# A change to a kernel

A Trainium2 kernel in raw Bass. Each change is traced through the code before it is run; then its result is given, and at the end why.

## The inputs

From the reference program:

~~~python
D_MODEL = 1024
BATCH = 1
SEQ = 256
DEPTH = 2
HEAD_DIM = 64
A_HEADS = 8
B_HEADS = 4
C_HEADS = 4
A_WIDTH = A_HEADS * HEAD_DIM
B_WIDTH = B_HEADS * HEAD_DIM
C_WIDTH = C_HEADS * HEAD_DIM
MIX_WIDTH = A_WIDTH + B_WIDTH + C_WIDTH
MOBA_BLOCK = 256
MOBA_TOPK = 3
MOBA_QCHUNK = 128
RET_CHUNK = 256
MLSTM_CHUNK = 128
PAD_MULT = 256
CONV_K = 4
RMS_EPS = 1e-6
HEAD_NORM_EPS = 1e-5
ROPE_BASE = 10000.0
SPLIT_SIZES = [A_WIDTH] * 4 + [B_WIDTH] * 4 + [C_WIDTH] * 5 + [C_HEADS, C_HEADS]
N_IN = sum(SPLIT_SIZES)
CTX_LEN = 256
GRID_W = 64
NA_HEADS = 6
NA_WIN_H = 8
NA_WIN_W = 16
NA_QBLK_W = 16
NA_KBLK_W = NA_QBLK_W + NA_WIN_W
SW_HEADS = 6
SW_KV_HEADS = 2
SW_WINDOW = 128
SW_BLOCK = 128
CONV_DIM = 256
CONV_WIDTH = 31
D_FF = 2816
EPS = 1e-6
NEG_INF = -1e30
N_BRANCH = 3
N_MOD = 9
A_DIM = NA_HEADS * HEAD_DIM
B_Q_DIM = SW_HEADS * HEAD_DIM
B_KV_DIM = SW_KV_HEADS * HEAD_DIM
IN_DIM = 3 * A_DIM + B_Q_DIM + 2 * B_KV_DIM + 2 * CONV_DIM + N_BRANCH * D_MODEL
def setup_inputs(seed=0):
    out = dict(first_inputs(seed))
    for name, value in second_inputs(seed + 1).items():
        if name != "x":
            out[name + "_2"] = value
    return out
def setup_inputs(seed=0):
    import zlib
    import numpy as np
    out = dict(_drawn_inputs(seed))
    spreads = {}
    factors = {'conv_b': 4.732,
     'ret_norm_w': 5.351,
     'mlstm_norm_w': 6.667,
     'b_gate_2': 8.0,
     'na_rpb_2': 8.0,
     'sw_sink_2': 8.0,
     'conv_dw_b_2': 6.837,
     'conv_ln_g_2': 3.577,
     'conv_ln_b_2': 8.0}
    for name, (base, spread) in spreads.items():
        noise = np.random.default_rng([zlib.crc32(name.encode()), seed]).standard_normal(out[name].shape)
        drawn = base * np.exp(spread * noise) if base else spread * noise
        out[name] = __import__('jax').numpy.asarray(drawn.astype(out[name].dtype))
    for name, factor in factors.items():
        out[name] = (out[name] * factor).astype(out[name].dtype)
    return out
~~~

## The kernel

This version passes the check below. Parts that the changes do not touch are left out, as marked.

~~~python
import concourse.bass as bass
from concourse import mybir
DEPTH = 2
D = 1024
NR = 5
NS = 3
HELD = 3
PARTS = ((0, 6), (6, 8), (14, 8))
DENSE_BANKS = (0, 1, 2)
X_, C_ = 0, 1
NORMS = ((0, X_), (1, X_), (3, C_), (2, X_), (3, X_), (4, C_), (4, X_), (5, C_), (5, X_), (6, C_), (6, X_), (7, C_),
         (7, X_), (8, X_), (9, X_))
class Unit:
    def __init__(self, src, mode, buf, stage, kb, first, last):
        self.src, self.mode, self.buf, self.stage, self.kb = src, mode, buf, stage, kb
        self.first, self.last = first, last
        self.kt = src[3]
# ... lines 18 to 21 left out
class Tile:
    def __init__(self, kind, l, i, bank, before, c0, n):
        self.kind, self.l, self.i, self.bank, self.before, self.c0, self.n = kind, l, i, bank, before, c0, n
        self.halves = range(c0 // 256, (c0 + n + 255) // 256)
        self.cols = slice(c0, c0 + n)
def mix(**steps):
    out = []
    for name, n in steps.items():
        if name == "D":
            n *= 2
        out += [((2 * i + 1) / (2 * n), name) for i in range(n)]
# ... lines 33 to 39 stand in the diff
            bank = DENSE_BANKS[turn[0] % len(DENSE_BANKS)]
            turn[0] += 1
        T.append(Tile(kind, l, i, bank, in_bank.get(bank), c0, n))
        in_bank[bank] = len(T) - 1
        return len(T) - 1
    def unit(src, mode, buf, stage, kb=0, first=True, last=True):
        U.append(Unit(src, mode, buf, stage, kb, first, last))
        return len(U) - 1
# ... lines 48 to 52 left out
    def feat(w, l, c0, nt, kind, buf, stage, n, i0=0, halves=None):
        us = [(unit((w, l, 0, 8, ((c0 + 128 * i, c0 + 128 * i + 128),)), "f", buf, stage), kind, l, i0 + i) for i in range(nt)]
        if halves:
            passes(us, halves)
        else:
            for u in us:
                passes([u], ((0, n),))
    def tokm(w, l, cols, kts, kind, buf, stage, nq, banks=None):
        ts = [tile(kind, l, q, sum(b - a for a, b in cols), banks and banks[q]) for q in range(nq)]
        k = 0
# ... lines 63 to 70 stand in the diff
    for l in range(DEPTH):
        order += ["0"] + (NORM if l else ["S", "S", "N", "H", "H"] + NORM[1:])
        feat("w_in", l, 3072, 4, "cp", "H1", l, 256)
        tokm("w_in", l, ((3584, 3840), (4352, 4360)), (3, 3, 2), "vcg", "H1", l, 2)
        order += mix(D=7)
        if l == 0:
            order += ["K"]
        feat("w_in", l, 2048, 4, "pj", "H1", l, 256, 12)
        tokm("w_in", l, ((3840, 4096), (2560, 2816)), (2, 2, 2, 2), "cobv", "H1", l, 2)
        order += mix(D=8, M=8, E=5)
        feat("w_in", l, 2816, 2, "silu", "H1", l, 256, 16)
        order += mix(D=2, M=2, T=2)
# ... lines 83 to 95 stand in the diff
    BORDER = ["("]
    BORDER += ["D", "V", "N", "D", "N", "V"]
    BORDER += ["D", "H", "N", "N", "D", "S", "N", "V"]
    BORDER += ["D", "H", "N", "N", "D", "N", "V"]
    BORDER += ["D", "N", "N", "S", "N", "H", "D", "N"]
    BORDER += ["D", "N", "N", "S", "D", "V", "N", "N"]
    BORDER += ["D", "N", "V", "D", "N", "N"]
    BORDER += ["D", "V", "N", "D"] + [")"] + ["D"] * 4
    def ffn(f, l, name, n, w, before, after):
# ... lines 105 to 123 left out
        return mix(D=nd - before - after, E=w) if w else mix(D=nd - before - after)
    def mixer(l, last, norm):
# ... lines 126 to 154 left out
        nu = 6 if last else 7
# ... lines 156 to 196 left out
        S[e].closes = True
# ... lines 198 to 206 left out
    for name in order:
        if name in "()":
            by_hand = name == "("
        elif name in "01":
# ... lines 211 to 213 left out
        else:
            if name == "N":
                if norm % 10 == 0 and not by_hand:
                    until("V", n["D"] // 2)
# ... lines 218 to 221 left out
            if name == "D" and not by_hand:
                e = n["D"] // 2
                if n["D"] % 2:
                    until("H", due[e + 1])
                    until("V", e)
                else:
# ... lines 228 to 234 stand in the diff
    def inc(self, *name):
        self.n += 1
        self.value[name] = self.n
        return self.sem, 1
    def same(self, *name):
        self.value[name] = self.n
    def at(self, *name):
        if not self.sealed:
            return self.sem, 0
        return self.sem, self.value[name]
# ... lines 245 to 247 left out
    def wait_ge(self, sem, value):
        if value > self.had.get(sem.name, 0):
            self.e.wait_ge(sem, value)
            self.had[sem.name] = value
class Counting:
    def then_inc(self, *a):
        return self
# ... lines 255 to 257 left out
    scalar_tensor_tensor = tensor_reduce = reciprocal = bn_stats = bn_aggr = memset = dma_start = op
def program(nc, t, out):
    f32 = mybir.dt.float32
    f32r = mybir.dt.float32r
# ... lines 262 to 268 stand in the diff
    RAW = sb("RAW", [128, NR, 1024])
    WH = sb("WH", [128, NS, 1024], f32r)
    WL = sb("WL", [128, NS, 1024], f32r)
    CST = sb("CST", [128, 5 * 128 + 64])
    IDN, TRI, ROT, CAU, CAT = (CST[:, 128 * i:128 * i + 128] for i in range(5))
# ... lines 274 to 278 left out
    MR = sb("MR", [128, 2, 16])
    MOD = sb("MOD", [128, DEPTH, 9, 8, 2])
# ... lines 281 to 283 left out
    def at(name, off, shape, d=f32):
        return nc.alloc_sbuf_tensor_at(name, shape, d, offset=R0 + int(off * K))
# ... lines 286 to 295 left out
    FT = at("FT", 64, [128, 2, 512])
    CB = at("CB", 106, [128, 2, 1024])
    AR = at("AR", 114, [128, 2, 1024])
    JK = at("JK", 81.5, [128, 1024], mybir.dt.bfloat16)
    PJ = at("PJ", 16, [128, 24, 256])
    VA = at("VA", 40, [128, 2, 512])
    VB = at("VB", 44, [128, 2, 256])
    VC = at("VC", 46, [128, 2, 4, 66])
    CO = at("CO", 48.25, [128, 2, 256])
# ... lines 305 to 317 stand in the diff
    YT = at("YT", 92.5, [128, 512])
    HC = at("HC", 95.5, [128, 512])
    MA = at("MA", 97.5, [128, 192])
    NU1 = at("NU1", 98.25, [128, 264])
# ... lines 322 to 324 left out
    HN = at("HN", 105.25, [128, 2, 80])
# ... lines 326 to 328 left out
    QB = at("QB", 56, [128, 4, 512])
# ... lines 330 to 333 left out
    CV = at("CV", 108.5, [128, 2, 512])
# ... lines 335 to 346 left out
    PS = [nc.alloc_psum_tensor(f"PS{i}", [128, 512], f32) for i in range(8)]
# ... lines 348 to 351 left out
    pd, ad, vd, gd = (signal(f"dense_{e}") for e in ("pe", "act", "dve", "pool"))
    pn, an, vn, gn = (signal(f"norm_{e}") for e in ("pe", "act", "dve", "pool"))
    pm, am, vm, gm = (signal(f"mlstm_{e}") for e in ("pe", "act", "dve", "pool"))
    pr, ar, vr, gr = (signal(f"ret_{e}") for e in ("pe", "act", "dve", "pool"))
    pa, aa, va = (signal(f"att1_{e}") for e in ("pe", "act", "dve"))
# ... lines 357 to 364 left out
    d_cst, d_x2, d_cs2, d_one, d_rpb, d_bm, d_cb, d_out = (
# ... lines 366 to 373 left out
    def half(x, h):
        return x[64 * (h % 2):64 * (h % 2) + 64]
    def heads(x, w):
        return x.rearrange("p (h d) -> p h d", d=w)
    def slot(j):
        return j - max(j0 for j0, _ in PARTS if j0 <= j)
    SHIFT = {3: 0, 4: 3, 5: 6, 6: 0, 7: 3, 8: 6}
    IF = MA[:, 0:16].rearrange("p (a b) -> p a b", b=8)
    F_, I_ = IF[:, :, 4:8], IF[:, :, 0:4]
    m8 = lambda i: MA[:, 16 + 8 * i:24 + 8 * i].rearrange("p (a b) -> p a b", b=4)
    LS, T1, T2, BB, RR, UU, NU_, WI, EM, DN = (m8(i) for i in range(10))
# ... lines 385 to 390 stand in the diff
        return (2, 2) if x >= 2 else (0, 4)
    def tensor_program(e):
        q = Waits(e)
        def mm(o, l, r, start=True, stop=True):
            return e.matmul(o, l, r, start=start, stop=stop)
        def released(d):
# ... lines 397 to 402 stand in the diff
            if kind in ("vcg", "cp", "cobv", "pj", "va", "qa", "v2", "qb", "ua", "ub", "gt0", "gt1", "gt2"):
                q.wait_ge(*ad.at("ev", d))
            if kind not in ("cp", "cobv", "pj", "va", "qa", "v2", "qb", "ua", "ub", "gt0", "gt1", "gt2"):
                q.wait_ge(*vd.at("ev", d))
        def operand(un, k, halves):
            l, kk = un.stage, un.kb + k
            if un.buf == "H1":
                q.wait_ge(*vn.at("h", l, kk, 0))
                return H1H[:, kk, :], H1L[:, kk, :]
            if un.buf == "H":
# ... lines 413 to 419 left out
            if un.buf == "Y1":
                if kk < 4:
                    q.wait_ge(*va.at("y", l, kk))
                elif kk < 6:
                    q.wait_ge(*vr.at("y", l, kk - 4))
# ... lines 425 to 494 left out
        def mlstm():
            P = PS[3]
            for l in range(DEPTH):
# ... lines 498 to 564 left out
                for i in range(2):
                    q.wait_ge(*vm.at("hn", l))
                    if i:
                        q.wait_ge(*vm.at("yt", l, 0))
# ... lines 569 to 573 left out
        def retention():
            PO = PS[7]
            for l in range(DEPTH):
                for i in range(4):
                    P = PS[4 + i % 2]
                    q.wait_ge(*ad.at("pj", l, 12 + i))
                    if i >= 2:
                        q.wait_ge(*vr.at("rt", l, i - 2))
                    mm(P[:, 0:256], ROT, PJ[:, 12 + i, :]).then_inc(*pr.inc("ro", l, i))
                    yield
                for h in range(5):
                    if h < 4:
                        P = PS[4 + h % 2]
                        q.wait_ge(*vr.at("ro", l, 3))
                        if h >= 2:
                            q.wait_ge(*vr.at("sc", l, h - 2))
                        kk, qq = half(PJ, h)[:, 14 + h // 2, :], half(PJ, h)[:, 12 + h // 2, :]
                        mm(P[:, 0:256], kk[:, 0:128], qq[:, 0:256])
                        mm(P[:, 256:384], kk[:, 128:256], qq[:, 128:256]).then_inc(*pr.inc("sc", l, h))
                    if h > 0:
                        g = h - 1
                        q.wait_ge(*vr.at("sc", l, g))
# ... lines 596 to 598 left out
                        S = PR[:, g % 2, :]
                        mm(PO[:, 64 * g:64 * g + 64], S[:, 0:128], vv(0))
                        mm(PO[:, 256 + 64 * g:320 + 64 * g], S[:, 128:256], vv(0), True, False)
                        mm(PO[:, 256 + 64 * g:320 + 64 * g], S[:, 256:384], vv(1), False, True).then_inc(
# ... lines 603 to 606 left out
                for i in range(2):
                    P = PS[4 + i]
                    q.wait_ge(*vr.at("hn", l))
                    for x in range(2):
                        c = 256 * x + 128 * i
                        y = e.transpose(P[:, 128 * x:128 * x + 128], YT[:, c:c + 128], IDN)
# ... lines 613 to 664 stand in the diff
                jobs = jobs2(l)
                n = len(jobs)
                for br in range(2):
                    for i in range(n + 2):
                        if i < n:
                            p, x = jobs[i]
                            if i or br:
                                q.wait_ge(*ab.at("exp", l, *((br, i - 1, 1) if i else (0, n - 1, 1))))
# ... lines 673 to 682 left out
                            k0, kt = keys2(x)
# ... lines 684 to 688 left out
                        if 0 <= j < n:
                            for a in range(2):
                                q.wait_ge(*vb.at("n", l, br, j, a))
                                if j or br:
                                    q.wait_ge(*ab.at("pt", l, *((br, j - 1, a) if j else (0, n - 1, a))))
# ... lines 694 to 698 left out
                        if 0 <= j < n and jobs[j][1] % 2:
                            p, x = jobs[j]
                            k0, kt = keys2(x)
# ... lines 702 to 705 left out
                            for y in range(kt):
                                q.wait_ge(*ad.at("v2", l, k0 + y))
# ... lines 708 to 746 left out
        return dict(D=dense(), N=norm(), M=mlstm(), T=retention(), A=attention1(), B=attention2(), P=rope(), L=lnorm())
    def scalar_program(e):
        q = Waits(e)
        def af(o, i, f, scale=1.0, bias=0.0, acc=None):
            if acc is None:
                return e.activation(o, i, f, bias=bias, scale=scale)
            return e.activation(o, i, f, bias=bias, scale=scale, accum_out=acc)
# ... lines 754 to 771 left out
        def evictions():
            silu = [0]
            for e_ in S:
                un = U[e_.u]
                for d in e_.tiles if un.last else ():
# ... lines 777 to 838 left out
                    elif x.kind in ("gt0", "gt1", "gt2"):
# ... lines 840 to 844 left out
                        af(MG[:, i % 4, 0:n], P[:, 0:n], ACT.Tanh, scale=0.5,
                           bias=ST2[:, 216 + 8 * br + i:217 + 8 * br + i]).then_inc(*ad.inc("ev", d))
# ... lines 847 to 857 left out
        def norm():
            for j, s in NORMS:
# ... lines 860 to 874 left out
                for k in range(8):
# ... lines 876 to 881 left out
                    else:
                        q.wait_ge(*vw.at("mod", (j - 3) // 3, SHIFT[j]))
                        af(H[:, k, c], NT[:, k % 2, c], ACT.Identity,
                           bias=MOD[:, (j - 3) // 3, SHIFT[j], k, s:s + 1]).then_inc(*an.inc("h", j, k, s))
                    yield
        def mlstm():
            for l in range(DEPTH):
# ... lines 889 to 899 left out
                for c in range(2):
# ... lines 901 to 903 left out
                    q.wait_ge(*vm.at("nu", l, c))
                    if c:
                        q.wait_ge(*pm.at("tp", l, 0))
                    for h in range(4):
                        i = af(MI[:, 1, 128 * h:128 * h + 128], MJ[:, 0, 128 * h:128 * h + 128], ACT.Exp,
                               bias=NU_[:, c, h:h + 1])
                    i.then_inc(*am.inc("w", l, c))
                    q.wait_ge(*vm.at("mt", l, c))
                    af(EM[:, c, :], DN[:, c, :], ACT.Exp, scale=-1.0).then_inc(*am.inc("em", l, c))
                    if c:
                        q.wait_ge(*vm.at("wi0", l))
                        af(WI[:, c, :], WI[:, c, :], ACT.Exp).then_inc(*am.inc("wi", l))
# ... lines 916 to 918 left out
                    af(MI[:, 0, :], PS[3][:, :], ACT.Copy).then_inc(*am.inc("pt", l, c))
                    yield
                    yield
                    if c == 0:
                        q.wait_ge(*vm.at("ws0", l))
                        af(WS, WS, ACT.Exp).then_inc(*am.inc("ws", l))
# ... lines 925 to 931 left out
                for i in range(2):
                    q.wait_ge(*vm.at("yt", l, i))
                    af(YH1[:, 6 + i, :], TM1[:, i, 256:512], ACT.Copy).then_inc(*am.inc("yh", l, i))
                    yield
        def retention():
            for l in range(DEPTH):
                for _ in range(15):
                    yield
                for i in range(2):
                    q.wait_ge(*vr.at("yt", l, i))
# ... lines 942 to 971 stand in the diff
                jobs = jobs2(l)
                n = len(jobs)
                for br in range(2):
                    for i in range(n + 2):
                        j = i - 1
                        if 0 <= j < n:
                            x = jobs[j][1]
                            kt = keys2(x)[1]
                            c = slice(128 * (x % 2), 128 * (x % 2) + 128)
                            for a in range(2):
# ... lines 982 to 984 left out
                                af(PT2[:, a, 0:kt, c], heads(PS[6 + a][:, 0:128 * kt], 128), ACT.Copy).then_inc(
                                    *ab.inc("pt", l, br, j, a))
                        if i < n:
                            p, x = jobs[i]
                            nk = 128 * keys2(x)[1]
                            for a in range(2):
# ... lines 991 to 994 left out
                                af(P2[:, 2 * (i % 2) + a, 0:nk], PS[4 + a][:, 0:nk], ACT.Exp, bias=ST2[:, g:g + 1],
                                   acc=ST2[:, 64 + g:65 + g]).then_inc(*ab.inc("exp", l, br, i, a))
                                if br:
                                    y = 192 + 2 * i + a
                                    af(ST2[:, y:y + 1], vec("sink", 6 * l + p + 3 * a), ACT.Exp, bias=ST2[:, g:g + 1]).then_inc(
                                        *ab.inc("sink", l, i, a))
                        j = i - 2
                        if 0 <= j < n and jobs[j][1] % 2:
# ... lines 1003 to 1005 left out
                            af(YH2[:, 3 * br + p, c], PS[3][:, 0:256], ACT.Copy).then_inc(*ab.inc("yh", l, br, j))
                        yield
        def lnorm():
            for l in range(DEPTH):
                nt = 2 if l == DEPTH - 1 else 4
                for x in range(nt):
                    yield
                    yield
                    for i in range(2):
                        V = LT[:, 1, 256 + 128 * i:384 + 128 * i]
# ... lines 1016 to 1028 left out
    def vector_program(e):
        q = Waits(e)
        def tt(o, a, b, op):
            return e.tensor_tensor(out=o, in0=a, in1=b, op=op)
        def ts(o, a, s1, s2, op0, op1):
            if op1 is None:
                return e.tensor_scalar(o, a, s1, None, op0)
            return e.tensor_scalar(o, a, s1, s2, op0, op1)
        def stt(o, a, s, b, op0, op1, acc=None):
            if acc is None:
                return e.scalar_tensor_tensor(out=o, in0=a, scalar=s, in1=b, op0=op0, op1=op1)
            return e.scalar_tensor_tensor(out=o, in0=a, scalar=s, in1=b, op0=op0, op1=op1, accum_out=acc)
        def rmax(o, i, neg):
            return e.tensor_reduce(o, i, AX.X, ALU.max, negate=neg)
# ... lines 1043 to 1055 left out
        def evictions():
            silu = [0]
            for e_ in S:
                un = U[e_.u]
                for d in e_.tiles if un.last else ():
# ... lines 1061 to 1084 left out
                    elif x.kind == "ga":
                        f, F = un.stage - 3, FT[:, i % 2, x.cols]
# ... lines 1087 to 1090 left out
                    elif x.kind == "gb":
                        f, F = un.stage - 3, FT[:, i % 2, x.cols]
# ... lines 1093 to 1116 left out
                    elif x.kind == "ub":
                        V = UT[:, 2, 0:n]
# ... lines 1119 to 1194 left out
        def head_norm(x, sig, l, src, dst, ready):
            S, A, V, R = HN[:, x, 0:48], HN[:, x, 48:64], HN[:, x, 64:72], HN[:, x, 72:80]
# ... lines 1197 to 1217 left out
        def mlstm():
            P = PS[3]
            for l in range(DEPTH):
                for i in range(4):
                    A = PJ[:, 20 + i, :]
# ... lines 1223 to 1334 left out
                for i in range(2):
                    V = TM1[:, i, 256:512]
                    q.wait_ge(*pm.at("y", l, i))
                    q.wait_ge(*vd.at("pj", l, 18 + i))
                    q.wait_ge(*vm.at("nw", l))
                    stt(V, PJ[:, 18 + i, :], SM[:, 34 + i:35 + i], P[:, 0:256], ALU.mult, ALU.mult).then_inc(*vm.inc("yt", l, i))
                    q.wait_ge(*am.at("yh", l, i))
                    tt(YL1[:, 6 + i, :], V, YH1[:, 6 + i, :].bitcast(f32), ALU.subtract).then_inc(*vm.inc("y", l, i))
                    yield
        def retention():
            PO = PS[7]
            for l in range(DEPTH):
                q.wait_ge(d_one, 48)
                ts(SM[:, 32:34], vec("ret_norm_w", 2 * l, 2), 0.5, None, ALU.mult, None).then_inc(*vr.inc("nw", l))
                for i in range(4):
                    P, A = PS[4 + i % 2], PJ[:, 12 + i, :]
                    q.wait_ge(*pr.at("ro", l, i))
                    if i:
                        q.wait_ge(*vr.at("ro", l, i - 1))
                    tt(RT[:, :], P[:, 0:256], CS1[:, 1, :], ALU.mult).then_inc(*vr.inc("rt", l, i))
                    tt(A, A, CS1[:, 0, :], ALU.mult).then_inc(*vr.inc("rc", l, i))
                    q.wait_ge(*vr.at("rc", l, i))
                    tt(A, A, RT[:, :], ALU.add).then_inc(*vr.inc("ro", l, i))
                    yield
                for h in range(5):
                    if h < 4:
# ... lines 1361 to 1363 left out
                        tt(PR[:, h % 2, :], PS[4 + h % 2][:, 0:384], DT[:, h, :], ALU.mult).then_inc(*vr.inc("sc", l, h))
# ... lines 1365 to 1368 left out
                for i in range(2):
                    q.wait_ge(*pr.at("y", l, i))
                    q.wait_ge(*vd.at("pj", l, 16 + i))
                    q.wait_ge(*vr.at("nw", l))
                    if i:
                        q.wait_ge(*vr.at("y", l, 0))
                    stt(RT[:, :], PJ[:, 16 + i, :], SM[:, 32 + i:33 + i], PS[4 + i][:, 0:256], ALU.mult, ALU.mult).then_inc(
                        *vr.inc("yt", l, i))
                    q.wait_ge(*ar.at("yh", l, i))
# ... lines 1378 to 1420 stand in the diff
                jobs = jobs2(l)
                n = len(jobs)
                for br in range(2):
                    for i in range(n + 2):
                        j = i - 1
                        if 0 <= j < n:
                            g = 2 * (n * br + j)
                            Z, Y = ST2[:, 64 + g:66 + g], ST2[:, 128 + g:130 + g]
                            if br:
                                q.wait_ge(*ab.at("sink", l, j, 1))
                                tt(Z, Z, ST2[:, 192 + 2 * j:194 + 2 * j], ALU.add).then_inc(*vb.inc("z", l, j))
                                q.wait_ge(*vb.at("z", l, j))
                            else:
                                q.wait_ge(*ab.at("exp", l, br, j, 1))
                            e.reciprocal(Y, Z).then_inc(*vb.inc("r", l, br, j))
                            q.wait_ge(*vb.at("r", l, br, j))
                            nk = 128 * keys2(jobs[j][1])[1]
                            for a in range(2):
                                P = P2[:, 2 * (j % 2) + a, 0:nk]
                                ts(P, P, Y[:, a:a + 1], None, ALU.mult, None).then_inc(*vb.inc("n", l, br, j, a))
                        if i < n:
                            p, x = jobs[i]
                            nk = 128 * keys2(x)[1]
                            q.wait_ge(*pb.at("s", l, br, i))
                            for a in range(2):
                                P = PS[4 + a]
                                if x < 2 and br == 0:
                                    q.wait_ge(*vk.at("bm", l))
                                    tt(P[:, 0:256], P[:, 0:256], BM[:, x, 2 * p + a, :], ALU.add).then_inc(*vb.inc("b", l, br, i, a))
                                elif x < 2:
                                    c = slice(128, 256) if x == 0 else slice(0, 128)
                                    tt(P[:, c], P[:, c], CAU if x == 0 else CAT, ALU.add).then_inc(*vb.inc("b", l, br, i, a))
                            for a in range(2):
                                P, g = PS[4 + a], 2 * (n * br + i) + a
                                M = ST2[:, g:g + 1]
                                if x < 2:
                                    q.wait_ge(*vb.at("b", l, br, i, a))
                                rmax(M, P[:, 0:nk], True).then_inc(*vb.inc("m" if br == 0 else "m0", l, br, i, a))
                            for a in range(2 if br else 0):
                                g, h = 2 * (n * br + i) + a, p + 3 * a
                                M = ST2[:, g:g + 1]
                                q.wait_ge(*vb.at("m0", l, br, i, a))
                                ts(M, M, SM[:, 56 + h:57 + h], None, ALU.min, None).then_inc(*vb.inc("m", l, br, i, a))
# ... lines 1464 to 1471 left out
        def rope():
            for l in range(DEPTH):
                q.wait_ge(d_cs2, 16)
                for i in range(4):
                    A, V = QB[:, i, 0:256], RT2[:, :]
# ... lines 1477 to 1484 left out
        def conv():
            for l in range(DEPTH):
                n = 256 if l == DEPTH - 1 else 512
                for j in range(31):
                    for i in range(2):
                        A = CV[:, i, 0:n].rearrange("p (s n) -> p s n", n=256)
# ... lines 1491 to 1537 left out
        def ada():
            for l in range(DEPTH):
# ... lines 1540 to 1542 left out
                for i in range(9):
                    both = l == 0 or i < 5
                    M = MR[:, i % 2, :]
                    for k in range(8):
# ... lines 1547 to 1552 left out
                        A = AR[:, y % 2, :]
# ... lines 1554 to 1590 left out
        return dict(S=splits(), N=norm(), M=mlstm(), T=retention(), A=attention1(), B=attention2(), P=rope(), C=conv(),
                    L=lnorm(), E=ada(), K=misc(), V=evictions())
    def pool_program(e):
        q = Waits(e)
        def tt(o, a, b, op):
            return e.tensor_tensor(out=o, in0=a, in1=b, op=op)
# ... lines 1597 to 1636 left out
        def mlstm():
            for l in range(DEPTH):
# ... lines 1639 to 1641 left out
                tt(HN[:, 1, 72:80], HN[:, 1, 64:72], MHALF[:, 0:8], ALU.pow).then_inc(*gm.inc("pow", l))
                for _ in range(5):
                    yield
        def retention():
            for l in range(DEPTH):
                for _ in range(12):
                    yield
                q.wait_ge(*vr.at("var", l))
                tt(HN[:, 0, 72:80], HN[:, 0, 64:72], MHALF[:, 0:8], ALU.pow).then_inc(*gr.inc("pow", l))
                for _ in range(5):
                    yield
        def lnorm():
            for l in range(DEPTH):
                for x in range(2 if l == DEPTH - 1 else 4):
                    q.wait_ge(*vl.at("var", l, x))
                    tt(SM[:, 24:25], SM[:, 16:17], MHALF[:, 0:1], ALU.pow).then_inc(*gl.inc("pow", l, x))
# ... lines 1658 to 1660 left out
        def ada():
# ... lines 1662 to 1668 left out
            for l in range(DEPTH):
# ... lines 1670 to 1674 left out
                load(72 * l)
                for x in range(72):
                    if x < 71:
                        load(72 * l + x + 1)
# ... lines 1679 to 1685 stand in the diff
                e.dma_start(scr[l, :, :], bass.AP(tensor=t["rpb"].tensor, offset=2790 * l, ap=[[0, 64], [1, 2790]])).then_inc(
                    d_rpb, 16)
            yield
            for l in range(DEPTH):
                q.wait_ge(d_rpb, 32)
# ... lines 1691 to 1746 left out
def constants():
# ... lines 1748 to 1765 left out
    alibi = np.where(k <= q, -(q - k).astype(f), f(-1e32)).astype(f)
    lg = np.log(f(1.0) - np.exp2(f(-5.0) - np.arange(4, dtype=f))).astype(f)
    dec = np.zeros((128, 4, 384), f)
    for h in range(4):
        d = (np.arange(256)[None, :] - i[:, None]).astype(f)
        full = np.where(d >= 0, np.exp((lg[h] * np.maximum(d, f(0.0))).astype(f)), f(0.0)).astype(f) * f(0.125)
        dec[:, h, 0:256] = full
        dec[:, h, 256:384] = full[:, 0:128]
    pos = np.arange(256, dtype=f)
    th = (f(1.0) / (f(10000.0) ** np.linspace(0.0, 1.0, 32, dtype=f))).astype(f)
    ang = (pos[:, None] * th[None, :]).astype(f).T
    cs1 = np.stack([np.tile(np.cos(ang), (4, 1)), np.tile(np.sin(ang), (4, 1))], axis=1).astype(f)
    inv = (f(10000.0) ** (-np.arange(16, dtype=f) / f(16))).astype(f)
# ... lines 1779 to 1784 stand in the diff
    import concourse.bacc as _bacc
    from concourse import mybir as _mybir
    from concourse.bass_utils import run_bass_kernel_spmd as _run
    nc = _bacc.Bacc("TRN2", target_bir_lowering=False, num_devices=1)
    a = {n: _np.asarray(v) for n, v in inputs.items()}
# ... lines 1790 to 1804 left out
    for u, un in enumerate(units):
        name, l, k0, kt, cols = un.src
# ... lines 1807 to 1822 left out
~~~

## The check

Each version is built for the chip and then run in the instruction-level simulator with its race detector on. The run must end, and the outputs must be finite and agree with the reference within bounds. A version can fail by a data race, a semaphore race, a deadlock, NaN or inf, wrong values, a read of memory that it has not written, or a refusal by the build. The simulator fills memory that was never written with NaN and refuses most reads of bytes that still belong to an earlier tile.

## Change 1, to the kernel above

~~~diff
--- before.py
+++ after.py
@@ -33,7 +33,7 @@
     return [name for _, name in sorted(out, key=lambda x: x[0])]
 def plan():
     U, S, T, order = [], [], [], []
-    in_bank, ropes = {}, {}
+    in_bank, ropes, att = {}, {}, {}
     turn = [0]
     def tile(kind, l, i, n, bank=None, c0=0):
         if bank is None:
@@ -63,8 +63,8 @@
         for kt in kts:
             S.append(Step(unit((w, l, k, kt, cols), "t", buf, stage, k, k == 0, k + kt == 8), 0, nq, ts))
             k += kt
-    def pairs(w, l, k0, kt, kind, buf, stage, kb, n):
-        for i in range(0, 8, 2):
+    def pairs(w, l, k0, kt, kind, buf, stage, kb, n, i0=0, nu=4):
+        for i in range(i0, i0 + 2 * nu, 2):
             S.append(Step(unit((w, l, k0, kt, ((128 * i, 128 * i + 256),)), "f", buf, stage, kb), 0, n,
                           [tile(kind, l, i, n), tile(kind, l, i + 1, n)]))
     NORM = ["N"] * 10
@@ -83,13 +83,22 @@
         feat("w_in", l, 0, 8, "pj", "H1", l, 256, 0)
         tokm("w_in", l, ((1024, 1536),), (2, 2, 2, 2), "va", "H1", l, 2)
         order += mix(D=12, M=14, T=15, E=6)
-        feat("w_in", l, 1536, 4, "silu", "H1", l, 256, 8)
-        order += mix(D=4, A=6, M=4)
+        def heads(i, n):
+            for j in range(i, i + n):
+                if j >= 2:
+                    att[l, j - 2] = T[tile("att", l, j - 2, 256)]
+            return ["A"] * n
+        feat("w_in", l, 1536, 2, "silu", "H1", l, 256, 8)
+        order += mix(D=2, M=2) + heads(0, 1)
+        feat("w_in", l, 1792, 2, "silu", "H1", l, 256, 10)
+        order += mix(D=2, M=2) + heads(1, 1)
         feat("w_in", l, 4096, 2, "silu", "H1", l, 256, 18)
-        order += mix(D=2, A=3, M=2) + ["F", "M", "M"]
-        pairs("w_out", l, 4, 4, "o1", "Y1", l, 4, 256)
-        order += mix(D=4, A=6, E=2)
-        order += mix(A=5)
+        order += mix(D=2, M=2) + ["M", "M"] + heads(2, 1)
+        pairs("w_out", l, 4, 4, "o1", "Y1", l, 4, 256, 0, 2)
+        order += mix(D=1, E=1) + heads(3, 1) + mix(D=1)
+        order += heads(4, 1)
+        pairs("w_out", l, 4, 4, "o1", "Y1", l, 4, 256, 4, 2)
+        order += mix(D=2, E=1) + heads(5, 1)
         pairs("w_out", l, 0, 4, "o0", "Y1", l, 0, 256)
         order += mix(D=4, N=10) if l else mix(D=4)
     order += NORM
@@ -228,7 +237,7 @@
                     until("S", due[e])
                     until("V", e - lag)
     order = out + ["V"] * (len(S) - n["V"])
-    return U, S, T, order, ropes
+    return U, S, T, order, ropes, att
 class Signal:
     def __init__(self, nc, name):
         self.sem, self.n, self.value, self.sealed = nc.alloc_semaphore("s_" + name), 0, {}, False
@@ -262,7 +271,7 @@
     ALU = mybir.AluOpType
     ACT = mybir.ActivationFunctionType
     AX = mybir.AxisListType
-    U, S, T, order, ROPE = plan()
+    U, S, T, order, ROPE, ATT = plan()
     NU = len(U)
     sb = lambda n, s, d=f32: nc.alloc_sbuf_tensor(n, s, d)
     X = sb("X", [128, 8, 512])
@@ -305,13 +314,12 @@
     YH1 = at("YH1", 50.25, [128, 8, 256], f32r)
     YL1 = at("YL1", 58.25, [128, 8, 256], f32r)
     DT = at("DT", 66.25, [128, 4, 384])
-    ALI = at("ALI", 72.25, [128, 2, 256])
+    ALI = at("ALI", 72.25, [128, 384])
     CS1 = at("CS1", 74.25, [128, 2, 256])
     CP = at("CP", 76.25, [128, 4, 260])
     ST1 = at("ST1", 80.5, [128, 256])
-    P1 = at("P1", 92.5, [128, 2, 256])
-    PT1 = at("PT1", 83.5, [128, 2, 256])
-    O1 = at("O1", 85.5, [128, 2, 2, 128])
+    P1 = at("P1", 92.5, [128, 2, 384])
+    PT1 = at("PT1", 83.5, [128, 2, 384])
     TM1 = at("TM1", 87.5, [128, 2, 512])
     RT = at("RT", 91.5, [128, 256])
     PR = at("PR", 92.5, [128, 2, 384])
@@ -385,6 +393,7 @@
     BL, MS, WS, MX, RHO = (m8(10 + i)[:, 0, :] for i in range(5))
     NUM = NU1[:, 0:260].rearrange("p (h d) -> p h d", d=65)
     SC0, KT, STT = MI, MK[:, 0:256], MK
+    ROWS1 = (slice(0, 128), slice(128, 384))
     def jobs2(l):
         return [(p, x) for p in range(3) for x in range(2 if l == DEPTH - 1 else 4)]
     def keys2(x):
@@ -397,6 +406,9 @@
             if d is None:
                 return
             kind = T[d].kind
+            if kind == "att":
+                q.wait_ge(*va.at("yt", T[d].l, T[d].i))
+                return
             if kind == "rope":
                 q.wait_ge(*vp.at("rt", T[d].l, T[d].i))
                 return
@@ -613,52 +625,42 @@
                     y.then_inc(*pr.inc("y", l, i))
                     yield
         def attention1():
-            LAG, NB = 2, 2
-            for l in range(DEPTH):
-                jobs = [(h, x) for h in range(8) for x in range(2)]
-                for i in range(16 + 2 * LAG):
-                    if i < 16:
-                        h, x = jobs[i]
-                        nk = 128 * (x + 1)
-                        P = PS[4 + 3 * (i % 2)][:, 0:nk]
-                        if i < 2:
+            for l in range(DEPTH):
+                for i in range(6):
+                    j = i - 2
+                    if j >= 0:
+                        d = ATT[l, j]
+                        released(d.before)
+                        P = PS[d.bank]
+                        for y in range(2):
+                            q.wait_ge(*ad.at("va", l, y))
+                            for a in range(2):
+                                q.wait_ge(*aa.at("pt", l, j, a))
+                                c = 128 * j + 64 * a
+                                z = mm(P[64 * a:64 * a + 64, 128 * y:256], VA[:, y, c:c + 64],
+                                       PT1[:, a, 0:256] if y == 0 else PT1[:, a, 256:384], y == 0, y == 1)
+                        z.then_inc(*pa.inc("v", l, j))
+                    if i < 4:
+                        if i:
+                            q.wait_ge(*aa.at("exp", l, i - 1, 1, 1))
+                        else:
                             q.wait_ge(*vr.at("yt", l, 1))
-                        else:
-                            q.wait_ge(*aa.at("exp", l, i - 2))
-                        q.wait_ge(*ad.at("pj", l, h // 2))
-                        q.wait_ge(*ad.at("pj", l, 4 + h // 2))
-                        mm(P, half(PJ, h)[:, h // 2, 128 * x:128 * x + 128], half(PJ, h)[:, 4 + h // 2, 0:nk]).then_inc(
-                            *pa.inc("s", l, i))
-                    j = i - LAG
-                    if 0 <= j < 16:
-                        P = PS[5]
-                        q.wait_ge(*aa.at("exp", l, j))
-                        if j:
-                            q.wait_ge(*aa.at("pt", l, j - 1))
-                        for x in range(jobs[j][1] + 1):
-                            y = e.transpose(P[:, 128 * x:128 * x + 128], P1[:, j % NB, 128 * x:128 * x + 128], IDN)
-                        y.then_inc(*pa.inc("t", l, j))
-                    j = i - 2 * LAG
-                    if 0 <= j < 16:
-                        h = jobs[j][0]
-                        P = PS[6][:, 64 * (j % 4):64 * (j % 4) + 64]
-                        q.wait_ge(*aa.at("pt", l, j))
-                        if j and j % 4 == 0:
-                            q.wait_ge(*va.at("yt", l, j // 4 - 1))
-                        elif j:
-                            q.wait_ge(*va.at("o", l, j - 1))
-                        kt = jobs[j][1] + 1
-                        for x in range(kt):
-                            q.wait_ge(*ad.at("va", l, x))
-                            y = mm(P, PT1[:, j % NB, 128 * x:128 * x + 128], VA[:, x, 64 * h:64 * h + 64], x == 0, x == kt - 1)
-                        y.then_inc(*pa.inc("v", l, j))
-                        if j % 4 == 3:
-                            y = j // 4
-                            P = PS[6][:, 256:512]
-                            q.wait_ge(*va.at("o", l, j))
-                            for x in range(2):
-                                i_ = e.transpose(P[:, 128 * x:128 * x + 128], O1[:, y % 2, x, :], IDN)
-                            i_.then_inc(*pa.inc("y", l, y))
+                        q.wait_ge(*ad.at("pj", l, i))
+                        q.wait_ge(*ad.at("pj", l, 4 + i))
+                        for x in range(2):
+                            for a in range(2):
+                                z = mm(PS[4 + 3 * a][:, ROWS1[x]], half(PJ, a)[:, i, 128 * x:128 * x + 128],
+                                       half(PJ, a)[:, 4 + i, 0:128 * (x + 1)])
+                        z.then_inc(*pa.inc("s", l, i))
+                    j = i - 1
+                    if 0 <= j < 4:
+                        for a in range(2):
+                            q.wait_ge(*va.at("n", l, j, a))
+                            if j:
+                                q.wait_ge(*aa.at("pt", l, j - 1, a))
+                            for y in range(3):
+                                z = e.transpose(PS[5 + a][:, 128 * y:128 * y + 128], P1[:, a, 128 * y:128 * y + 128], IDN)
+                            z.then_inc(*pa.inc("t", l, j, a))
                     yield
         def attention2():
             for l in range(DEPTH):
@@ -942,30 +944,28 @@
                     af(YH1[:, 4 + i, :], RT[:, :], ACT.Copy).then_inc(*ar.inc("yh", l, i))
                     yield
         def attention1():
-            LAG, NB = 2, 2
-            for l in range(DEPTH):
-                for i in range(16 + 2 * LAG):
-                    if i < 16:
-                        nk = 128 * (i % 2 + 1)
-                        P = PS[4 + 3 * (i % 2)][:, 0:nk]
-                        q.wait_ge(*va.at("m", l, i))
-                        if i >= NB:
-                            q.wait_ge(*pa.at("t", l, i - NB))
-                        af(P1[:, i % NB, 0:nk], P, ACT.Exp, bias=ST1[:, i:i + 1], acc=ST1[:, 64 + i:65 + i]).then_inc(
-                            *aa.inc("exp", l, i))
-                    j = i - LAG
-                    if 0 <= j < 16:
-                        nk = 128 * (j % 2 + 1)
-                        q.wait_ge(*pa.at("t", l, j))
-                        if j >= NB:
-                            q.wait_ge(*pa.at("v", l, j - NB))
-                        af(PT1[:, j % NB, 0:nk], PS[5][:, 0:nk], ACT.Copy).then_inc(
-                            *aa.inc("pt", l, j))
-                    j = i - 2 * LAG
-                    if 0 <= j < 16 and j % 4 == 3:
-                        y = j // 4
-                        q.wait_ge(*va.at("yt", l, y))
-                        af(YH1[:, y, :], RT[:, :], ACT.Copy).then_inc(*aa.inc("yh", l, y))
+            for l in range(DEPTH):
+                for i in range(6):
+                    j = i - 2
+                    if j >= 0:
+                        q.wait_ge(*va.at("yt", l, j))
+                        af(YH1[:, j, :], RT[:, :], ACT.Copy).then_inc(*aa.inc("yh", l, j))
+                    j = i - 1
+                    if 0 <= j < 4:
+                        for a in range(2):
+                            q.wait_ge(*pa.at("t", l, j, a))
+                            if j:
+                                q.wait_ge(*pa.at("v", l, j - 1))
+                            af(PT1[:, a, :], PS[5 + a][:, 0:384], ACT.Copy).then_inc(*aa.inc("pt", l, j, a))
+                    if i < 4:
+                        for a in range(2):
+                            for x in range(2):
+                                g = 4 * i + 2 * a + x
+                                q.wait_ge(*va.at("m", l, i, a, 1))
+                                if i:
+                                    q.wait_ge(*pa.at("t", l, i - 1, a))
+                                af(P1[:, a, ROWS1[x]], PS[4 + 3 * a][:, ROWS1[x]], ACT.Exp, bias=ST1[:, g:g + 1],
+                                   acc=ST1[:, 64 + g:65 + g]).then_inc(*aa.inc("exp", l, i, a, x))
                     yield
         def attention2():
             for l in range(DEPTH):
@@ -1378,43 +1378,42 @@
                     tt(YL1[:, 4 + i, :], RT[:, :], YH1[:, 4 + i, :].bitcast(f32), ALU.subtract).then_inc(*vr.inc("y", l, i))
                     yield
         def attention1():
-            LAG = 2
-            for l in range(DEPTH):
-                jobs = [(h, x) for h in range(8) for x in range(2)]
-                for i in range(16 + 2 * LAG):
-                    if i < 16:
-                        h, x = jobs[i]
-                        nk = 128 * (x + 1)
-                        P = PS[4 + 3 * (i % 2)][:, 0:nk]
+            for l in range(DEPTH):
+                for i in range(6):
+                    j = i - 1
+                    if 0 <= j < 4:
+                        Z, Y = ST1[:, 64 + 4 * j:68 + 4 * j], ST1[:, 128 + 4 * j:132 + 4 * j]
+                        q.wait_ge(*aa.at("exp", l, j, 1, 1))
+                        e.reciprocal(Y, Z).then_inc(*va.inc("r", l, j))
+                        q.wait_ge(*va.at("r", l, j))
+                        for a in range(2):
+                            for x in range(2):
+                                P = P1[:, a, ROWS1[x]]
+                                z = ts(P, P, Y[:, 2 * a + x:2 * a + x + 1], None, ALU.mult, None)
+                            z.then_inc(*va.inc("n", l, j, a))
+                    o = i - 2
+                    if o >= 0:
+                        q.wait_ge(*pa.at("v", l, o))
+                        q.wait_ge(*vd.at("pj", l, 8 + o))
+                        if o:
+                            q.wait_ge(*va.at("y", l, o - 1))
+                        else:
+                            q.wait_ge(*vr.at("y", l, 1))
+                        stt(RT[:, :], PJ[:, 8 + o, :], 0.5, PS[ATT[l, o].bank][:, 0:256], ALU.mult, ALU.mult).then_inc(
+                            *va.inc("yt", l, o))
+                    if i < 4:
                         q.wait_ge(*pa.at("s", l, i))
-                        stt(P, ALI[:, x, 0:nk], 2.0 ** -(h + 1), P, ALU.mult, ALU.add).then_inc(*va.inc("b", l, i))
-                        q.wait_ge(*va.at("b", l, i))
-                        rmax(ST1[:, i:i + 1], P, True).then_inc(*va.inc("m", l, i))
-                    j = i - LAG
-                    if 0 <= j < 16:
-                        q.wait_ge(*aa.at("exp", l, j))
-                        e.reciprocal(ST1[:, 128 + j:129 + j], ST1[:, 64 + j:65 + j]).then_inc(*va.inc("r", l, j))
-                    j = i - 2 * LAG
-                    if 0 <= j < 16:
-                        h, x = jobs[j]
-                        y = j // 4
-                        q.wait_ge(*pa.at("v", l, j))
-                        q.wait_ge(*va.at("r", l, j))
-                        if y >= 2:
-                            q.wait_ge(*pa.at("y", l, y - 2))
-                        ts(O1[:, y % 2, x, 64 * (h % 2):64 * (h % 2) + 64], PS[6][:, 64 * (j % 4):64 * (j % 4) + 64],
-                           ST1[:, 128 + j:129 + j], None, ALU.mult, None).then_inc(*va.inc("o", l, j))
-                        if j % 4 == 3:
-                            q.wait_ge(*pa.at("y", l, y))
-                            q.wait_ge(*vd.at("pj", l, 8 + y))
-                            if y:
-                                q.wait_ge(*va.at("y", l, y - 1))
-                            else:
-                                q.wait_ge(*vr.at("y", l, 1))
-                            stt(RT[:, :], PJ[:, 8 + y, :], 0.5, PS[6][:, 256:512], ALU.mult, ALU.mult).then_inc(
-                                *va.inc("yt", l, y))
-                            q.wait_ge(*aa.at("yh", l, y))
-                            tt(YL1[:, y, :], RT[:, :], YH1[:, y, :].bitcast(f32), ALU.subtract).then_inc(*va.inc("y", l, y))
+                        for a in range(2):
+                            P = PS[4 + 3 * a][:, 0:384]
+                            stt(P, ALI[:, :], 2.0 ** -(2 * i + a + 1), P, ALU.mult, ALU.add).then_inc(*va.inc("b", l, i, a))
+                        for a in range(2):
+                            q.wait_ge(*va.at("b", l, i, a))
+                            for x in range(2):
+                                g = 4 * i + 2 * a + x
+                                rmax(ST1[:, g:g + 1], PS[4 + 3 * a][:, ROWS1[x]], True).then_inc(*va.inc("m", l, i, a, x))
+                    if o >= 0:
+                        q.wait_ge(*aa.at("yh", l, o))
+                        tt(YL1[:, o, :], RT[:, :], YH1[:, o, :].bitcast(f32), ALU.subtract).then_inc(*va.inc("y", l, o))
                     yield
         def attention2():
             for l in range(DEPTH):
@@ -1679,7 +1678,7 @@
                     yield
         def misc():
             for o, i in ((CS1, "cs1"), (DT, "decay"), (ALI, "alibi")):
-                e.dma_start(o[:, :, :], t[i]).then_inc(d_one, 16)
+                e.dma_start(o[...], t[i]).then_inc(d_one, 16)
             e.dma_start(CS2[:, :, :], t["cs2"]).then_inc(d_cs2, 16)
             e.dma_start(X[:, :, 256:512], t["ctxT"].rearrange("(k p) n -> p k n", p=128)).then_inc(d_x2, 16)
             for l in range(DEPTH):
@@ -1779,6 +1778,7 @@
     tk = np.arange(256)
     a2 = np.concatenate([(tk // 64).astype(f)[:, None] * inv, (tk % 64).astype(f)[:, None] * inv], axis=1).astype(f).T
     cs2 = np.stack([np.tile(np.cos(a2), (4, 1)), np.tile(np.sin(a2), (4, 1))], axis=1).astype(f)
+    alibi = np.concatenate([alibi[:, 0, 0:128], alibi[:, 1, :]], axis=1)
     return {"cst": cst, "alibi": alibi, "decay": dec, "cs1": cs1, "cs2": cs2}
 def kernel(**inputs):
     import numpy as _np
~~~

### Trace

1. The hunks, in order.
- plan: new dict `att`; `pairs` gains `i0`, `nu`; `heads` allots dense-bank tiles of kind "att"; the 4-tile silu feat splits into two; `o1` pairs split 2+2; six "A" steps per layer; "F" leaves this part of the order; `plan` returns `att`.
- SBUF: ALI becomes [128,384]; P1 and PT1 become [128,2,384]; O1 goes; `ROWS1` = 0:128 and 128:384.
- `released`: kind "att" waits on `va "yt"`.
- PE, ACT and DVE `attention1`: rewritten per head pair; scores in PS4/PS7, transposes in PS5/PS6, output in `PS[d.bank]`.
- misc: `o[...]`; constants: alibi concatenated to 384 columns.

2. Step counts. D: old 4+2+4=10; new 2+2+2+1+1+2=10. M: old 4+2+2=8; new 2+2+2+2=8. E: 2 and 2. A: six `heads(i,1)`, six yields per layer on each engine. The silu columns 1536+256=1792 with i0 8 and 10 give the same tiles. The lines that handle "F" are left out.

3. Space. P1 at 92.5 KiB is 2·384·4 = 3072 bytes and ends at 95.5, where HC begins. PT1 at 83.5 ends at 86.5, below TM1 at 87.5, inside the freed O1 range. ALI is 1536 bytes, under the old 2048. No new overlap among the printed tensors.

4. Does P1 overwrite live retention data? PR and YT sit at 92.5. The first exp waits `va "m"`, behind `pa "s"`, behind `vr "yt" (l,1)`, which follows the YT transposes through `pr "y"`. That chain also frees PS4, PS5 and PS7.

5. Is the dense bank of an "att" tile held against a later-issued eviction? `heads(2,1)` allots att 0 after silu tiles 18 and 19, and its A comes after those D steps. With three banks, `before` is silu tile 11. Att 1 is allotted after four `o1` tiles (T0..T3) but runs after `mix(D=1)`, which is two "D" names. Att 0 has bank b; T0 b+1, T1 b+2, T2 b, T3 b+1; att 1 gets b+2, before = T1, from the first pairs step, already issued. Att 2 gets bank b, before = T2, and runs after the second step. Att 3 follows T4..T7 and both their steps; its before is T5. Whether the "V" for those tiles precedes the A in the order lies in lines 198 to 227, partly left out; the irregular `D=1, heads, D=1` placement agrees with this bank arithmetic. T2 waits `va yt 0`, issued in A(2), earlier in order. That closes.

6. Cross-engine cycle within a step i=2.
- PE: v(0) needs pt(0) from ACT step 1. s(2) needs exp(1,1,1) from ACT step 1. t(1,a) needs n(1,a) from DVE step 2, first item, which needs only exp(1,1,1).
- DVE: n(1), yt(0) needs v(0), b(2) needs s(2), m(2), y(0) needs yh(0).
- ACT: yh(0) needs yt(0); pt(1) needs t(1) and v(0); exp(2) needs m(2) and t(1).
Every wait is met by an item that sits before any dependence on it. At i=5 only v(3), yt(3), yh(3) and y(3) remain; pt(3) came at i=4. No cycle.

7. The output matmuls: can two accumulation groups in one bank destroy each other? The order is (y0,a0) start, (y0,a1) start, (y1,a0), (y1,a1). a0 writes partitions 0–63, a1 64–127. The Trainium skill page "PSUM — Partial Sum Buffer" states that a start clears bits only on the quadrants it writes and that groups in different quadrants of one bank are independent. The y=1 matmuls add on columns 128:256, which y=0 set. Shapes: lhsT `VA[:, y, c:c+64]` M=64, rhs 256 or 128 columns, out `128*y:256`. They match.

8. Values. P1[a] holds q0·k0 in 0:128, q1·k0 in 128:256, q1·k1 in 256:384. Its transposes give [k0,q0], [k0,q1], [k1,q1], so `PT1[:, a, 0:256]` is k0 against all queries and `256:384` is k1 against q1. Head h=2i+a gives slope `2.0 ** -(2*i+a+1)` and V column 128j+64a = 64h. g=4i+2a+x matches `Y[:, 2*a+x]`. The alibi concatenation matches ROWS1. Normalisation moves before the transpose, per query partition. The values agree.

9. The score matmuls.
`mm(PS[4+3a][:, ROWS1[x]], half(PJ,a)...)`, order x outer and a inner. a=0 uses partitions 0–63 into PS4; a=1 uses 64–127 into PS7. Different row tiles write different banks, which respects the warning on the same PSUM page about row tiles sharing a bank. The increment is on the last matmul; the skill page "TensorE: Matmul & The Clock Gate" states that matmuls complete in program order. The x=1 start clears bits, not the data in 0:128.

10. Bank sharing between engines.
- PS4/PS7: exp(i,a,0) waits `m (i,a,1)`, so both rmax reads of that bank have ended. DVE meanwhile touches only the other bank. s(i+1) waits exp(i,1,1), the last ACT read; b(i+1) follows s(i+1).
- PS5+a: the transposes wait pt(j−1,a); the copy waits t(j,a). At j=0, PS5 is covered by step 4. PS6's earlier user is not printed; the same chain precedes its first write.
- Att bank: DVE reads after v(o); the next tile waits yt through `released`.

11. SBUF hazards.
- P1: exp(i) waits t(i−1,a), which waited n(i−1,a); n's increment is on the second `ts`, and the two `ts` write disjoint columns, so no read follows a write unwaited. At i=0 no t wait is needed; step 4 applies.
- PT1: the copy for j waits v(j−1); v(j) waits pt(j,a). In the next layer, t(0) is issued on PE after v(3) of the layer before and pt(0) waits on it.
- ST1: reciprocal waits exp(j,1,1), `ts` waits r(j); slots are distinct per g, up to 143.
- RT: yt(o) waits y(o−1), which waited yh(o−1); for o=0 it waits `vr y (l,1)`. y(o) reads RT after yh(o), which waited yt(o).
- The single wait on the last exp, for all four sums, leans on ACT's strict FIFO queue and its counted semaphore.

12. Signal names. Every `at` has an `inc`, among them "n" (j,a), "m" (i,a,x), "exp" (i,a,x), "pt" (j,a), "t" (j,a), "v" j, "yt", "yh", "y" for 0..3, used by `operand` for kk<4. "o" and pa "y" are removed on both sides. The DVE `stt` has one PSUM tensor input. `o[...]` and the DRAM shape of "alibi" depend on builder lines left out. The ALI load is waited by `d_one, 48` in DVE retention, earlier on the same engine.

13. Weighing. No fault is shown by the printed lines. The riskiest new access is the write into a dense bank by att tiles, closed by `released(d.before)` and the "att" branch waiting on `va "yt"`; the interleaved accumulation groups close by quadrant. Residual risk lies in unseen scheduling of V steps (deadlock), the dropped "F" step, and eviction code meeting a `before` of kind "att". The forecast is a pass.

Verdict before the run: it passes the check (chance of passing: 70 in 100).

### Result

The version passed the check. It also gave the right result on a Trainium2 chip.

## Why change 1 passed

A near version failed with a data race:

~~~text
PsumBankConflict: PSUM bank conflict (core 0): Activation READ(PS4) and the earlier DVE READ(PS4) both use PSUM bank 4, partitions 0-31, and nothing orders them: the earlier instruction is DVE instruction #227 and engine Activation is only synchronized with DVE instructions through #226.
Prior Instruction I-4507 : DVE TensorReduce out=[dt.float32@ST1_74_set+1:[[256, 128], [1, 1]]] in=[dt.float32@PS4_set+128:[[512, 128], [1, 256]]] op=AluOpType.max axis=AxisListType.X negate=True  update:S[s_att1_dve]++1
[cut]
~~~

From that version to this one:

~~~diff
--- before.py
+++ after.py
@@ -962,5 +962,5 @@
                             for x in range(2):
                                 g = 4 * i + 2 * a + x
-                                q.wait_ge(*va.at("m", l, i, a, x))
+                                q.wait_ge(*va.at("m", l, i, a, 1))
                                 if i:
                                     q.wait_ge(*pa.at("t", l, i - 1, a))
~~~

The tightest place is the score banks, `PS[4 + 3 * a]`, which DVE and ACT both read. DVE issues two `rmax` per bank, x=0 on columns 0:128 and x=1 on 128:384, each incrementing `va "m" (l, i, a, x)`. ACT's `Exp` reads the same bank.

The deciding rule is on the Trainium skill page "PSUM — Partial Sum Buffer": two engines in one bank and quadrant at once collide, reads against reads included, even on disjoint columns. The guard must go by bank, not by address.

This version has `q.wait_ge(*va.at("m", l, i, a, 1))`, so the first `Exp` on a bank starts only after DVE's last read of it. DVE's remaining `rmax` pair for a=1 reads PS7 while ACT reads PS4.

The near version waited on `("m", l, i, a, x)`. For a=0, x=0 that covers only the first `rmax`. The message matches: ACT is synchronized through DVE #226, and #227 is I-4507, a max reduce of `PS4_set+128`, 256 columns, into `ST1_74_set+1`, which is g=1 (i=0, a=0, x=1). The ACT read is the x=0 `Exp`, on columns 0:128, because the x=1 `Exp` waited on the increment of #227 itself. The data dependency held there; only the bank was shared. The near version on a chip: not run.

The trace in hindsight. Step 10 decided it: "exp(i,a,0) waits `m (i,a,1)`, so both rmax reads of that bank have ended", the line the near version lacked.

Step 13 ranked the att tiles' dense bank as riskiest; the near run points to the score banks instead.

Steps resting on left-out lines: 2 (the "F" step), 4 (the release of PS7), 5 (placement of "V"), 10 (earlier user of PS6), 12 (`o[...]`, the shape of "alibi"). The simulator pass settles those doubts for deadlock, races and the build, and the chip run gave right values with the interleaved accumulation groups of step 7.

To carry over. When a change packs several column blocks into one PSUM bank and both DVE and ACT read them, DVE first, check that ACT's first read waits for DVE's last access to that bank before it, not only for the result of its own block.
